# A change to a kernel

A Trainium2 kernel in raw Bass. Each change is traced through the code before it is run; then its result is given, and at the end why.

## The inputs

From the reference program:

~~~python
D_MODEL = 1024
BATCH = 1
SEQ = 1024
DEPTH = 1
HEAD_DIM = 64
N_ATTN_HEADS = 12
ATTN_WIDTH = N_ATTN_HEADS * HEAD_DIM
CONV_CHANNELS = D_MODEL // 4
MIX_WIDTH = ATTN_WIDTH + CONV_CHANNELS
IN_WIDTH = 3 * ATTN_WIDTH + 2 * CONV_CHANNELS
CONV_WIDTH = 31
DILATED_BRANCHES = ((128, 1), (512, 4), (2048, 16))
ATTN_BLOCK = 128
ROPE_THETA = 500000.0
ROPE_DIM = HEAD_DIM // 4
N_EXPERTS = 32
TOP_K = 4
D_FF = D_MODEL
SWIGLU_LIMIT = 7.0
SWIGLU_ALPHA = 1.702
MOE_BLOCK = 128
PLE_DIM = 256
NORM_EPS = 1e-6
kernel_name = "hymba_dilated_conformer_moe_ple_layer"
_drawn_inputs = setup_inputs
def setup_inputs(seed: int = 0) -> dict:
    key = jax.random.key(seed)
    ks = jax.random.split(key, 24)
    f32 = jnp.float32
    nrm = lambda k, shape, scale: jax.random.normal(k, shape, f32) * scale
    gain = lambda k, shape: 1.0 + 0.05 * jax.random.normal(k, shape, f32)
    x = jax.random.normal(ks[0], (BATCH, SEQ, D_MODEL), f32)
    p = jax.random.normal(ks[1], (DEPTH, BATCH, SEQ, PLE_DIM), f32)
    offsets = jax.random.randint(ks[2], (BATCH, 1), 0, 4096, dtype=jnp.int32)
    positions = offsets + jnp.arange(SEQ, dtype=jnp.int32)[None, :]
    return {
        "x": x,
        "p": p,
        "positions": positions,
        "g_mix_pre": gain(ks[3], (DEPTH, D_MODEL)),
        "w_in": nrm(ks[4], (DEPTH, D_MODEL, IN_WIDTH), D_MODEL ** -0.5),
        "w_dw": nrm(ks[5], (DEPTH, CONV_WIDTH, 1, CONV_CHANNELS), CONV_WIDTH ** -0.5),
        "b_dw": nrm(ks[6], (DEPTH, CONV_CHANNELS), 0.01),
        "g_conv_ln": gain(ks[7], (DEPTH, CONV_CHANNELS)),
        "b_conv_ln": nrm(ks[8], (DEPTH, CONV_CHANNELS), 0.01),
        "w_out": nrm(ks[9], (DEPTH, MIX_WIDTH, D_MODEL), MIX_WIDTH ** -0.5),
        "g_mix_post": gain(ks[10], (DEPTH, D_MODEL)),
        "g_ffn_pre": gain(ks[11], (DEPTH, D_MODEL)),
        "w_router": nrm(ks[12], (DEPTH, D_MODEL, N_EXPERTS), D_MODEL ** -0.5),
        "b_router": nrm(ks[13], (DEPTH, N_EXPERTS), 0.01),
        "w_gate_up": nrm(ks[14], (DEPTH, N_EXPERTS, D_MODEL, 2 * D_FF), D_MODEL ** -0.5),
        "b_gate_up": nrm(ks[15], (DEPTH, N_EXPERTS, 2 * D_FF), 0.01),
        "w_down": nrm(ks[16], (DEPTH, N_EXPERTS, D_FF, D_MODEL), D_FF ** -0.5),
        "b_down": nrm(ks[17], (DEPTH, N_EXPERTS, D_MODEL), 0.01),
        "g_ffn_post": gain(ks[18], (DEPTH, D_MODEL)),
        "w_ple": nrm(ks[19], (DEPTH, PLE_DIM, D_MODEL), PLE_DIM ** -0.5),
        "w_ple_gate": nrm(ks[20], (DEPTH, D_MODEL, D_MODEL), D_MODEL ** -0.5),
        "g_ple_post": gain(ks[21], (DEPTH, D_MODEL)),
    }
def setup_inputs(seed=0):
    import zlib
    import numpy as np
    out = dict(_drawn_inputs(seed))
    spreads = {}
    factors = {'b_gate_up': 8.0, 'b_down': 8.0}
    for name, (base, spread) in spreads.items():
        noise = np.random.default_rng([zlib.crc32(name.encode()), seed]).standard_normal(out[name].shape)
        drawn = base * np.exp(spread * noise) if base else spread * noise
        out[name] = __import__('jax').numpy.asarray(drawn.astype(out[name].dtype))
    for name, factor in factors.items():
        out[name] = (out[name] * factor).astype(out[name].dtype)
    return out
~~~

## The kernel

This version passes the check below. Parts that the changes do not touch are left out, as marked.

~~~python
from contextlib import ExitStack
import concourse.bass as bass
from concourse import mybir
P = 128
F32 = mybir.dt.float32
F32R = mybir.dt.float32r
I32 = mybir.dt.int32
U32 = mybir.dt.uint32
ALU = mybir.AluOpType
ACT = mybir.ActivationFunctionType
T = 1024
D = 1024
NT = T // P
KD = D // P
HEADS = 12
HD = 64
AW = HEADS * HD
PAIRS = HEADS // 2
CC = 256
TAPS = 31
TAPS_PER_PAIR = (TAPS - 1) // PAIRS
E = 32
# ... lines 23 to 30 left out
MAX_ITEMS = E + T * TOPK // (BLK + 1)
MAX_BLOCKS = E + T * TOPK // P
PIECES = 12
RAW = 6
# ... lines 35 to 47 left out
def layer(nc, x, p_in, positions, g_mix_pre, w_in, w_dw, b_dw, g_conv_ln, b_conv_ln, w_out, g_mix_post,
# ... lines 49 to 51 left out
    with outer:
        stack = [outer]
        def sb(name, shape, dt=F32):
            return stack[-1].enter_context(nc.sbuf_tensor(name, shape, dt))
        def sem(name):
            return outer.enter_context(nc.semaphore(name))
        bank = outer.enter_context(nc.psum_tensor("bank", [P, 8, 512], F32))
        def banks(b, n=1):
            return bank[:, b:b + n, :].rearrange("p b c -> p (b c)")
        h1_dram = nc.dram_tensor("h1_scratch", (T, D), F32, kind="Internal").ap()
        u2_dram = nc.dram_tensor("u2_scratch", (T, D), F32, kind="Internal").ap()
        list_dram = nc.dram_tensor("token_list", (E * T, 1), I32, kind="Internal").ap()
# ... lines 64 to 67 left out
        ident = cst[:, 0:128]
        rotm = cst[:, 128:256]
# ... lines 70 to 77 left out
        raw = sb("raw", [P, RAW, 4, 512])
        zeros = sb("zeros", [P, 256])
        pre = ExitStack()
        outer.enter_context(pre)
        stack.append(pre)
        xall = sb("xall", [P, NT, D])
        mixT = xall
        uT = sb("uT", [P, KD, T])
        mid = ExitStack()
        pre.enter_context(mid)
# ... lines 88 to 94 stand in the diff
        V = sb("V", [P, NT, P])
        S = [sb(f"S{i}", [P, T]) for i in range(3)]
        PT = [sb(f"PT{i}", [P, T]) for i in range(2)]
        mlog = sb("mlog", [P, T])
        cosT = sb("cosT", [P, T])
        sinT = sb("sinT", [P, T])
        glu = sb("glu", [P, 2, TAPS - 1 + T])
        conv = sb("conv", [P, 2, T])
        o_sb = sb("o_sb", [P, 2, P])
        stat = sb("stat", [P, 64])
# ... lines 105 to 111 stand in the diff
        stack.pop()
        mid.close()
        proj = ExitStack()
        pre.enter_context(proj)
        stack.append(proj)
        wout = uT[:, :, :]
        mixS = [sb(f"mixS{i}", [P, KD, P]) for i in range(2)]
        xr = [sb(f"xr{i}", [P, D]) for i in range(2)]
        h1 = [sb(f"h1_{i}", [P, D]) for i in range(2)]
        u2 = [sb(f"u2_{i}", [P, D]) for i in range(2)]
        u2T = sb("u2T", [P, KD, P])
# ... lines 123 to 125 left out
        wr = sb("wr", [P, KD, E])
# ... lines 127 to 142 left out
        zero_i = sb("zero_i", [P, E * T // P], I32)
# ... lines 144 to 147 left out
        first = sb("first", [P, E])
# ... lines 149 to 164 left out
        xhi = sb("xhi", [P, 2, KD, P], F32R)
        xlo = sb("xlo", [P, 2, KD, P], F32R)
        hhi = sb("hhi", [P, 2, KD, P], F32R)
        hlo = sb("hlo", [P, 2, KD, P], F32R)
# ... lines 169 to 182 left out
        wpg = raw[:, 0:4].rearrange("p a b c -> p (a b c)").rearrange("p (k n) -> p k n", k=KD)
        wpl = raw[:, 4].rearrange("p b c -> p (b c)").rearrange("p (k n) -> p k n", k=2)
# ... lines 185 to 188 left out
        h2T = sb("h2T", [P, KD, P])
# ... lines 190 to 197 left out
        stack.pop()
        fin.close()
        tick = sem("tick")
        cst_in = sem("cst_in")
        vec_in = sem("vec_in")
        zeros_set = sem("zeros_set")
        rows_zero = sem("rows_zero")
        taps_in = sem("taps_in")
# ... lines 206 to 212 stand in the diff
        x_rstd = sem("x_rstd")
        xn_ready = sem("xn_ready")
        xt_done = sem("xt_done")
        ut_ready = sem("ut_ready")
        glu_pad = sem("glu_pad")
        cproj_done = sem("cproj_done")
        sig_ready = sem("sig_ready")
        glu_ready = sem("glu_ready")
        conv_step = sem("conv_step")
        angle_step = sem("angle_step")
        trig_ready = sem("trig_ready")
        proj_done = sem("proj_done")
        raw_ready = sem("raw_ready")
        rot_done = sem("rot_done")
# ... lines 227 to 233 stand in the diff
        mask_done = sem("mask_done")
        negmax = sem("negmax")
        exp_done = sem("exp_done")
        pt_done = sem("pt_done")
        pt_act = sem("pt_act")
        pt_dve = sem("pt_dve")
        pv_done = sem("pv_done")
        rden_done = sem("rden_done")
        o_ready = sem("o_ready")
        ot_done = sem("ot_done")
        mix_ready = sem("mix_ready")
# ... lines 245 to 316 left out
        def read(eng, n, what):
            hi = {EXPERT: E - 1, ROW: E * T - BLK, TWO: 1, NTWO: MAX_ITEMS, LIVE: 1, BEFORE: MAX_ITEMS,
                  YROW: (MAX_BLOCKS - 2) * P}[what]
            return eng.value_load(tab[0:1, bass.ds(n * 8 + what, 1)], min_val=0, max_val=hi)
# ... lines 321 to 330 left out
        def expert_piece(sp, e, c, slot):
            dst = raw[:, slot]
            if c < 8:
                j, half = c // 2, c % 2
                rows = w_gate_up[0, bass.ds(e, 1), half * 512:half * 512 + 512, :].rearrange(
                    "e (k p) n -> p (e k) n", p=P)
                sp.dma_start(dst[:, :, 0:256], rows[:, :, j * 256:j * 256 + 256]).then_inc(raw_in[slot], 16)
                sp.dma_start(dst[:, :, 256:512],
                             rows[:, :, DFF + j * 256:DFF + j * 256 + 256]).then_inc(raw_in[slot], 16)
            else:
                dcol, half = (c - 8) % 2, (c - 8) // 2
                rows = w_down[0, bass.ds(e, 1), half * 512:half * 512 + 512, :].rearrange(
                    "e (k p) n -> p (e k) n", p=P)
                sp.dma_start(dst, rows[:, :, dcol * 512:dcol * 512 + 512]).then_inc(raw_in[slot], 16)
        def raw_value(n, c):
            first = 32
            second = 32 if c % RAW < 2 else 16
            return n * (first + second) + (first if c < RAW else first + second)
        def pool_fin(pool):
            def fetch5(i, s):
                t = 2 * i + s
                hold(pool, rsel_set, t + 1)
                for k in range(TOPK):
                    pool.indirect_dma_start(out=yg[s][:, k], out_offset=None, in_=y_dram,
                                            in_offset=bass.IndirectOffsetOnAxis(ap=rsel[:, s, k:k + 1], axis=0)
                                            ).then_inc(yg_in[s], 16)
            with pool.Fori(0, NT // 2) as i:
                fetch5(i, 0)
                fetch5(i, 1)
        def experts_pe(pe):
            pe.sem_inc(w_free, SPLIT)
            pe.wait_ge(bias_zero, 2)
            def turn_rows(b, k, before):
# ... lines 364 to 366 left out
                elif before is not None:
                    pe.wait_ge(xlo_ready[1], before)
                for j in range(KD):
                    mm = pe.transpose(banks(4, 2)[:, j * P:j * P + P], xg[:, b, j * P:j * P + P], ident)
                mm.then_inc(xt4_done[b], 1)
            def turn_hidden(b, j, k):
                pe.wait_ge(hid_ready[b], 4 * k + j + 1)
                pe.wait_ge(hlo_ready[b], 4 * k + j)
                for h in range(2):
                    mm = pe.transpose(banks(6 + b)[:, h * P:h * P + P], hid[:, b, j % 2, h * P:h * P + P], ident)
                mm.then_inc(ht_done[b], 1)
            def products(n, b, c, k):
                if c < 8:
                    q, half, stat_hi, stat_lo = c // 2, c % 2, xhi, xlo
                else:
                    q, half, stat_hi, stat_lo = 4 + (c - 8) % 2, (c - 8) // 2, hhi, hlo
                dst = banks(2 * b + q % 2)
                if half == 0:
# ... lines 385 to 393 left out
                    mm = pe.matmul(dst, one_r[:], bsp[:, q * 512:q * 512 + 512], start=True, stop=False)
                    if b == 0 and q in (3, 5):
                        mm.then_inc(bias_used[kind], 1)
# ... lines 397 to 399 left out
                for j in range(4):
                    if c == 9 and j == 2:
                        turn_hidden(b, 3, k)
                    kt = half * 4 + j
                    last = half == 1 and j == 3
                    pe.matmul(dst, stat_hi[:, b, kt], whi[:, s, j], start=False, stop=False)
                    pe.matmul(dst, stat_lo[:, b, kt], whi[:, s, j], start=False, stop=False)
                    mm = pe.matmul(dst, stat_hi[:, b, kt], wlo[:, s, j], start=False, stop=last)
                return mm
# ... lines 409 to 411 left out
            with pe.Fori(0, MAX_ITEMS) as n:
                with pe.If(read(pe, n, LIVE) > 0):
# ... lines 414 to 418 left out
                    for c in range(PIECES):
                        pe.wait_ge(lo_ready, PIECES * n + c + 1)
                        with pe.If(two > 0):
                            mm = products(n, 1, c, k1)
                            if c in (1, 3, 5, 7):
                                mm.then_inc(gu_done, 1)
                            if c in (10, 11):
                                mm.then_inc(y_done, 1)
                            if c in (3, 5, 7):
                                turn_hidden(1, (c - 3) // 2, k1)
                        mm = products(n, 0, c, n)
                        mm.then_inc(w_free, 1)
# ... lines 431 to 438 left out
            pe.transpose(banks(7)[:, 0:P], ident, ident).then_inc(stage4_end, 1)
            pe.wait_ge(stage4_end, 4)
        def out_pe(pe):
            pe.wait_ge(w5_in, 32)
            def turn5(i, s):
                t = 2 * i + s
                pe.wait_ge(ffn_dve, F5 * t + F5)
                for k in range(KD):
                    pe.transpose(banks(0, 2)[:, k * P:k * P + P], h2[s][:, k * P:k * P + P], ident)
                for k in range(2):
                    mm = pe.transpose(banks(2)[:, k * P:k * P + P], pt[s][:, k * P:k * P + P], ident)
                mm.then_inc(t5_done, 1)
                pe.wait_ge(t5_ready, 2 * t + 2)
                pe.wait_ge(ple_read, t)
                for half in range(2):
                    for k in range(KD):
                        pe.matmul(banks(4 + half), h2T[:, k], wpg[:, k, half * 512:half * 512 + 512],
                                  start=(k == 0), stop=(k == KD - 1))
                    for k in range(2):
                        mm = pe.matmul(banks(6 + half), pT[:, k], wpl[:, k, half * 512:half * 512 + 512],
                                       start=(k == 0), stop=(k == 1))
                mm.then_inc(g5_done, 1)
            with pe.Fori(0, NT // 2) as i:
                turn5(i, 0)
                turn5(i, 1)
        def act_fin(act):
            act.activation(ysb[:, 0, 0:1], ysb[:, 0, 1:2], ACT.Copy).then_inc(stage4_end, 1)
# ... lines 466 to 473 left out
            def columns5(i, s):
                act.wait_ge(t5_done, 2 * i + s + 1)
                act.activation(h2T[:].rearrange("p k n -> p (k n)"), banks(0, 2), ACT.Copy).then_inc(t5_ready, 1)
                act.activation(pT[:].rearrange("p k n -> p (k n)"), banks(2)[:, 0:2 * P], ACT.Copy).then_inc(t5_ready, 1)
# ... lines 478 to 495 left out
            with act.Fori(0, NT // 2 - 1) as i:
# ... lines 497 to 501 left out
        def experts_dve(dve):
            def split_lo(n, c):
                dve.wait_ge(hi_ready, PIECES * n + c + 1)
                dve.tensor_tensor(wlo[:, c % SPLIT], raw[:, c % RAW], whi[:, c % SPLIT].bitcast(F32),
# ... lines 506 to 540 left out
            with dve.Fori(0, MAX_ITEMS) as n:
# ... lines 542 to 572 left out
        def out_dve(dve):
            def pick(i, s):
                t = 2 * i + s
                dve.tensor_copy(rsel[:, s], row_of[:, bass.ds(t, 1)].rearrange("p t k -> p (t k)")).then_inc(rsel_set, 1)
            def ffn_part(i, s, following=True):
# ... lines 578 to 581 left out
                gt = gate[:, bass.ds(t, 1)].rearrange("p t k -> p (t k)")
# ... lines 583 to 588 left out
                if following:
# ... lines 590 to 625 left out
            def pair5(i, following=True):
                ffn_part(i, 1)
                ple_part(i, 0)
                ffn_part(i + 1, 0, following)
                ple_part(i, 1)
            with dve.Fori(0, NT // 2 - 2) as i:
                pair5(i)
            pair5(NT // 2 - 2, False)
            ffn_part(NT // 2 - 1, 1, False)
            ple_part(NT // 2 - 1, 0)
            ple_part(NT // 2 - 1, 1)
        @block.sync
        def _(sp):
            sp.dma_start(cst[:], consts).then_inc(cst_in, 16)
            sp.dma_start(xall[:], x[0].rearrange("(t p) d -> p t d", p=P)).then_inc(x_in, 16)
# ... lines 641 to 647 stand in the diff
                             b_gate_up[0, :, h * DFF:h * DFF + DFF].rearrange("e (j n) -> e j n", n=256)
                             ).then_inc(bias_raw_in, 16)
# ... lines 650 to 667 stand in the diff
            sp.dma_start(br[:], b_router[0].partition_broadcast(P)).then_inc(vec3_in, 16)
            sp.dma_start(gpost[:], g_mix_post[0].partition_broadcast(P)).then_inc(vec3_in, 16)
            sp.dma_start(gffn[:], g_ffn_pre[0].partition_broadcast(P)).then_inc(vec3_in, 16)
            for s in range(2):
                sp.dma_start(xr[s][:], x[0, s * P:s * P + P, :]).then_inc(xr_in[s], 16)
            sp.wait_ge(zero_set, 1)
            sp.dma_start(list_dram.rearrange("(p n) o -> p (n o)", p=P), zero_i[:]).then_inc(list_zero, 16)
            def store3(i, s):
                t = 2 * i + s
                sp.wait_ge(d3, D3 * t + 4)
                sp.dma_start(h1_dram[bass.ds(t * P, P), :], h1[s][:]).then_inc(h1_out[s], 16)
                sp.wait_ge(d3, D3 * t + 7)
                sp.dma_start(u2_dram[bass.ds(t * P, P), :], u2[s][:]).then_inc(u2_out[s], 16)
            with sp.Fori(0, NT // 2 - 1) as i:
                for s in range(2):
                    store3(i, s)
                    sp.dma_start(xr[s][:], x[0, bass.ds((2 * i + s + 2) * P, P), :]).then_inc(xr_in[s], 16)
# ... lines 685 to 695 left out
            def bias_rows(e, k):
                lo, hi = (0, 2 * DFF) if k == 0 else (2 * DFF, 3 * DFF)
                for part in range(2):
                    sp.dma_start(bsp[32 * part:32 * part + 1, lo:hi].bitcast(F32),
                                 bias_dram[bass.ds(e, 1), part, lo:hi]).then_inc(bias_in[k], 16)
# ... lines 701 to 703 left out
            with sp.Fori(0, MAX_ITEMS) as n:
# ... lines 705 to 723 left out
            def load5(i, s):
                t = 2 * i + s
                sp.dma_start(h2[s][:], h1_dram[bass.ds(t * P, P), :]).then_inc(h5_in[s], 16)
                sp.dma_start(pt[s][:], p_in[0, 0, bass.ds(t * P, P), :]).then_inc(h5_in[s], 16)
            def store5(i, s):
                t = 2 * i + s
                sp.wait_ge(ple_dve, L5 * t + L5)
                sp.dma_start(out[0, bass.ds(t * P, P), :], h2[s][:]).then_inc(out_dma[s], 16)
            load5(0, 0)
            load5(0, 1)
            with sp.Fori(0, NT // 2 - 1) as i:
# ... lines 735 to 743 left out
        def _(pool):
            pool.memset(zeros[:], 0.0).then_inc(zeros_set, 1)
            pool.memset(ones[:], 1.0).then_inc(ones_set, 1)
            pool.memset(glu[:, :, 0:TAPS - 1], 0.0).then_inc(glu_pad, 1)
            pool.dma_start(gpre[:], col(g_mix_pre[0], KD), allow_slow_non_contiguous=True).then_inc(vec_in, 16)
            pool.dma_start(S[0][:].bitcast(I32), positions[0].partition_broadcast(P)).then_inc(vec_in, 16)
            for k, v in enumerate((b_dw, g_conv_ln, b_conv_ln)):
                pool.dma_start(cvec[:, k], col(v[0], 2), allow_slow_non_contiguous=True).then_inc(taps_in, 16)
            for c in range(2):
                pool.dma_start(wdw[:, c], w_dw[0, :, 0, c * P:c * P + P].rearrange("k p -> p k"),
                               allow_slow_non_contiguous=True).then_inc(taps_in, 16)
# ... lines 755 to 763 stand in the diff
            pool.wait_ge(stage2_end, 4)
            pool.memset(zero_i[:], 0).then_inc(zero_set, 1)
            pool.wait_ge(list_zero, 16)
            with pool.Fori(0, NT) as t:
                hold(pool, d3, D3 * t + D3)
                for k in range(TOPK):
                    pool.indirect_dma_start(out=list_dram, out_offset=bass.IndirectOffsetOnAxis(
                        ap=row_i[:, k:k + 1], axis=0), in_=tid_i[:], in_offset=None).then_inc(ids_out, 16)
# ... lines 772 to 780 left out
            def fetch_rows(n, b, k):
                row = read(pool, n, ROW) + b * P
                pool.wait_ge(xt4_done[b], k)
                pool.dma_start(ids[:, b:b + 1], list_dram[bass.ds(row, P), :]).then_inc(ids_in[b], 16)
                hold(pool, ids_in[b], 16 * k + 16)
                pool.indirect_dma_start(out=xg[:, b], out_offset=None, in_=u2_dram,
                                        in_offset=bass.IndirectOffsetOnAxis(ap=ids[:, b:b + 1], axis=0)
# ... lines 788 to 793 left out
            with pool.Fori(0, MAX_ITEMS) as n:
# ... lines 795 to 801 left out
        def _(pe):
            pe.wait_ge(cst_in, 16)
            def turn_x(i, s):
# ... lines 805 to 807 left out
                for k in range(KD):
                    mm = pe.transpose(banks(2 * s, 2)[:, k * P:k * P + P], xn[s][:, k * P:k * P + P], ident)
                mm.then_inc(xt_done, 1)
            turn_x(0, 0)
            turn_x(0, 1)
            with pe.Fori(1, NT // 2) as i:
                turn_x(i, 0)
                turn_x(i, 1)
            def project(w, m, first_bank):
                for half in range(2):
                    for k in range(KD):
                        mm = pe.matmul(banks(first_bank + half), w(k, m), uT[:, k, half * 512:half * 512 + 512],
                                       start=(k == 0), stop=(k == KD - 1))
                return mm
            pe.wait_ge(ut_ready, NT)
            pe.wait_ge(wc_in, 16)
            for c in range(2):
# ... lines 825 to 831 stand in the diff
                    pe.wait_ge(mask_done, 16 * g + u - 1)
                n = (i + 1) * P
                r = slice(hd * HD, hd * HD + HD)
                for c in range(0, n, 512):
                    w = min(512, n - c)
                    mm = pe.matmul(banks(2 * (u % 2) + c // 512)[:, 0:w], qT[r, i * P:i * P + P], kT[r, c:c + w],
                                   start=True, stop=True)
                mm.then_inc(s_done, 1)
            def turn_probs(g, u):
                i = u // 2
                pe.wait_ge(exp_done, 16 * g + u + 1)
                if u >= 1:
                    pe.wait_ge(pt_act, 16 * g + u)
                if u >= 9:
                    pe.wait_ge(pt_dve, 8 * g + u - 8)
                for k in range(i + 1):
                    mm = pe.transpose(banks(4, 2)[:, k * P:k * P + P], S[u % 3][:, k * P:k * P + P], ident)
                mm.then_inc(pt_done, 1)
            def values(g, u):
                i, hd = u // 2, u % 2
                pe.wait_ge(pt_act, 16 * g + u + 1)
# ... lines 853 to 888 stand in the diff
                scores(g, 1)
# ... lines 890 to 903 stand in the diff
                    pe.wait_ge(mix_ready, NT * PAIRS)
                for half in range(2):
                    for c in range(2):
                        src = conv[:, c, half * 512:half * 512 + 512] if r == 0 else S[c][:, half * 512:half * 512 + 512]
                        mm = pe.matmul(banks(2 * r + half), ones[:], src, start=(c == 0), stop=(c == 1))
                mm.then_inc(ln_pe, 1)
            pe.transpose(banks(7)[:, 0:P], ident, ident).then_inc(stage2_end, 1)
            pe.wait_ge(stage2_end, 4)
            pe.wait_ge(wout_in, 16)
            pe.wait_ge(vec3_in, 64)
            def out_proj(i, s):
# ... lines 915 to 918 left out
                for half in range(2):
                    for k in range(KD):
                        mm = pe.matmul(banks(2 * s + half), mixS[s][:, k], wout[:, k, half * 512:half * 512 + 512],
                                       start=(k == 0), stop=(k == KD - 1))
                mm.then_inc(out_done, 1)
            def route(i, s):
                t = 2 * i + s
                pe.wait_ge(d3, D3 * t + 7)
                for k in range(KD):
                    mm = pe.transpose(banks(4, 2)[:, k * P:k * P + P], u2[s][:, k * P:k * P + P], ident)
                mm.then_inc(u2t_done, 1)
                pe.wait_ge(u2t_ready, t + 1)
                for k in range(KD):
                    mm = pe.matmul(banks(6)[:, 0:E], u2T[:, k], wr[:, k], start=(k == 0), stop=(k == KD - 1))
                mm.then_inc(logit_done, 1)
# ... lines 934 to 938 left out
            with pe.Fori(0, NT // 2 - 1) as i:
# ... lines 940 to 949 left out
            pe.transpose(banks(7)[:, 0:P], ident, ident).then_inc(stage3_end, 1)
# ... lines 951 to 955 left out
        def _(act):
            act.wait_ge(x_in, 16)
            with act.Fori(0, NT) as t:
                act.wait_ge(x_stat, t)
                act.activation(PT[0][:], xall[:, bass.ds(t, 1)].rearrange("p t d -> p (t d)"), ACT.Square,
                               accum_out=stat[:, bass.ds(t, 1)]).then_inc(x_stat, 1)
# ... lines 962 to 964 left out
            def scale_x(i, s, first=False):
                t = 2 * i + s
                if not first:
                    act.wait_ge(xt_done, t - 1)
                act.activation(xn[s][:], xall[:, bass.ds(t, 1)].rearrange("p t d -> p (t d)"), ACT.Copy,
                               scale=stat[:, bass.ds(8 + t, 1)]).then_inc(xn_ready, 1)
            scale_x(0, 0, True)
            scale_x(0, 1, True)
            with act.Fori(1, NT // 2) as i:
# ... lines 974 to 976 left out
            act.activation(bias_top.bitcast(F32R), bias_all, ACT.Copy).then_inc(bias_hi, 1)
            for c in range(2):
                act.wait_ge(cproj_done, c + 1)
                act.activation(PT[c][:], banks(4 * c + 2, 2), ACT.Sigmoid).then_inc(sig_ready, 1)
            act.wait_ge(angle_step, 16)
            act.activation(sinT[:], S[1][:], ACT.Sin).then_inc(trig_ready, 1)
            act.activation(cosT[:], S[2][:], ACT.Sin).then_inc(trig_ready, 1)
            act.wait_ge(zeros_set, 1)
# ... lines 985 to 1001 stand in the diff
                    act.activation(S[u % 3][:, 0:n], S[u % 3][:, 0:n], ACT.Exp, bias=stat[:, 32 + u % 4:33 + u % 4],
                                   accum_out=stat[:, 36 + u % 4:37 + u % 4]).then_inc(exp_done, 1)
                def probs(u):
                    n = min((u // 2 + 1) * P, 512)
                    act.wait_ge(pt_done, 16 * g + u + 1)
                    if u >= 2:
                        act.wait_ge(pv_done, 16 * g + u - 1)
                    act.activation(PT[u % 2][:, 0:n], banks(4)[:, 0:n], ACT.Copy).then_inc(pt_act, 1)
# ... lines 1010 to 1025 stand in the diff
            act.wait_ge(ln_dve, 5)
            act.activation(PT[0][:], PT[1][:], ACT.Sqrt).then_inc(ln_act, 1)
            for c in range(2):
                act.wait_ge(ln_dve, 7 + 2 * c)
                act.activation(S[c][:], conv[:, c], ACT.Sigmoid).then_inc(ln_act, 1)
            act.wait_ge(ln_act, 5)
            act.activation(PT[0][:, 0:1], PT[1][:, 0:1], ACT.Copy).then_inc(stage2_end, 1)
            act.wait_ge(stage2_end, 4)
            def stage_mix(i, s):
# ... lines 1035 to 1037 left out
                act.activation(mixS[s][:], mixT[:, :, bass.ds(t * P, P)], ACT.Copy).then_inc(stage_a, 1)
            def norms(i, s):
# ... lines 1040 to 1051 left out
                act.activation(u2T[:].rearrange("p k n -> p (k n)"), banks(4, 2), ACT.Copy).then_inc(u2t_ready, 1)
            stage_mix(0, 0)
            stage_mix(0, 1)
            with act.Fori(0, NT // 2 - 1) as i:
# ... lines 1056 to 1064 left out
            act.activation(junk3[:, 0:1], junk3[:, 1:2], ACT.Copy).then_inc(stage3_end, 1)
# ... lines 1066 to 1068 left out
            def split_hi(n, c):
                act.wait_ge(raw_in[c % RAW], raw_value(n, c))
                act.wait_ge(w_free, PIECES * n + c + 1)
                act.activation(whi[:, c % SPLIT], raw[:, c % RAW], ACT.Copy).then_inc(hi_ready, 1)
            def columns(b, k):
                act.wait_ge(xt4_done[b], k + 1)
                act.activation(xhi[:, b].rearrange("p k n -> p (k n)"), banks(4, 2), ACT.Copy).then_inc(xhi_ready[b], 1)
            def sigmoid(b, j, k):
                act.wait_ge(gat_ready[b], 4 * k + j + 1)
                act.activation(sig[:, b], gat[:, b], ACT.Sigmoid, scale=ALPHA).then_inc(sig_done[b], 1)
            def hidden(b, j, k):
                act.wait_ge(ht_done[b], 4 * k + j + 1)
                act.activation(hhi[:, b, 2 * j:2 * j + 2].rearrange("p k n -> p (k n)"), banks(6 + b)[:, 0:256],
                               ACT.Copy).then_inc(hhi_ready[b], 1)
            def rows_out(n, row, b, d, k):
# ... lines 1084 to 1089 left out
                act.activation(ysb[:, b, d * 512:d * 512 + 512], banks(2 * b + d), ACT.Copy).then_inc(y_used[b][d], 1)
                if d == 1:
                    act.wait_ge(y_used[b][1], k + 1)
                    act.dma_start(y_dram[bass.ds(row + b * P, P), :], ysb[:, b]).then_inc(y_out[b], 16)
# ... lines 1094 to 1098 left out
            with act.Fori(0, MAX_ITEMS) as n:
# ... lines 1100 to 1136 left out
        def _(dve):
# ... lines 1138 to 1143 left out
            def columns_x(i, s, last=False):
                t = 2 * i + s
                dve.wait_ge(xt_done, t + 1)
                dve.tensor_tensor(uT[:, :, bass.ds(t * P, P)],
                                  banks(2 * s, 2).rearrange("p (k n) -> p k n", k=KD),
                                  gpre[:].unsqueeze(2).to_broadcast([P, KD, P]), ALU.mult).then_inc(ut_ready, 1)
            with dve.Fori(0, NT // 2) as i:
# ... lines 1151 to 1153 left out
            pos, ang, rs, rc, kk = S[0], vT, S[1], S[2], qT
# ... lines 1155 to 1158 left out
            for turn, dst in ((0.0, rs), (0.25, rc)):
# ... lines 1160 to 1163 left out
                dve.scalar_tensor_tensor(out=dst[:], in0=kk[:], scalar=-C1, in1=ang[:], op0=ALU.mult,
                                         op1=ALU.add).then_inc(angle_step, 1)
                dve.wait_ge(angle_step, a.up())
                dve.scalar_tensor_tensor(out=dst[:], in0=kk[:], scalar=-C2, in1=dst[:], op0=ALU.mult,
                                         op1=ALU.add).then_inc(angle_step, 1)
                dve.wait_ge(angle_step, a.up())
                dve.scalar_tensor_tensor(out=dst[:], in0=kk[:], scalar=-C3, in1=dst[:], op0=ALU.mult,
                                         op1=ALU.add).then_inc(angle_step, 1)
                dve.wait_ge(angle_step, a.up())
                dve.tensor_scalar(dst[:], dst[:], turn * TWO_PI, PI_IN, ALU.add, ALU.min).then_inc(angle_step, 1)
# ... lines 1174 to 1178 left out
            dve.wait_ge(glu_pad, 1)
            dve.wait_ge(tables_in, 16)
            dve.wait_ge(taps_in, 80)
            for c in range(2):
                dve.wait_ge(sig_ready, c + 1)
                dve.tensor_tensor(glu[:, c, TAPS - 1:], banks(4 * c, 2), PT[c][:], ALU.mult).then_inc(glu_ready, 1)
            for c in range(2):
                dve.wait_ge(glu_ready, c + 1)
# ... lines 1187 to 1208 stand in the diff
                    dve.wait_ge(s_done, 16 * g + u + 1)
                    hold(dve, pt_done, 16 * g + max(u - 2, 0))
                    mx = stat[:, 40 + u % 4:41 + u % 4]
                    dve.tensor_tensor_reduce(out=S[u % 3][:, 0:n], in0=banks(2 * (u % 2), 2)[:, 0:n],
                                             in1=mlog[:, T - n:T], scale=1.0, scalar=NEG, op0=ALU.add, op1=ALU.max,
                                             accum_out=mx).then_inc(mask_done, 1)
                    dve.wait_ge(mask_done, 16 * g + u + 1)
                    dve.tensor_scalar(stat[:, 32 + u % 4:33 + u % 4], mx, -1.0, None, ALU.mult).then_inc(negmax, 1)
                def output(u):
# ... lines 1218 to 1221 left out
                    dve.wait_ge(rden_done, 16 * g + u + 1)
                    dve.wait_ge(pv_done, 16 * g + u + 1)
                    if i >= 2:
                        dve.wait_ge(ot_done, NT * g + i - 1)
                    dve.tensor_scalar(o_sb[:, i % 2, hd * HD:hd * HD + HD], banks(6)[:, 0:HD], rd, None,
                                      ALU.mult).then_inc(o_ready, 1)
                mask_max(0)
                mask_max(1)
# ... lines 1230 to 1235 stand in the diff
                        dve.wait_ge(pv_done, 16 * g + u - 1)
                        dve.tensor_copy(PT[u % 2][:, 512:n], banks(5)[:, 0:n - 512]).then_inc(pt_dve, 1)
                    if u >= 1:
                        output(u - 1)
                output(15)
            n = Count()
            dve.wait_ge(conv_step, 2 * TAPS)
            dve.tensor_copy(stat[:, 48:49], stat[:, 40:41]).then_inc(ln_dve, 1)
            n.up()
            dve.wait_ge(ln_pe, 1)
            for c in range(2):
                dve.scalar_tensor_tensor(out=conv[:, c], in0=banks(0, 2), scalar=-1.0 / CC, in1=conv[:, c],
# ... lines 1248 to 1255 left out
            for c in range(2):
                dve.tensor_tensor(conv[:, c], conv[:, c], PT[0][:], ALU.mult).then_inc(ln_dve, 1)
                dve.wait_ge(ln_dve, n.up())
                dve.tensor_scalar(conv[:, c], conv[:, c], cvec[:, 1, c:c + 1], cvec[:, 2, c:c + 1],
                                  ALU.mult, ALU.add).then_inc(ln_dve, 1)
                n.up()
            for c in range(2):
                dve.wait_ge(ln_act, 4 + c)
                dve.tensor_tensor(mixT[:, PAIRS + c], conv[:, c], S[c][:], ALU.mult).then_inc(ln_dve, 1)
                dve.wait_ge(ln_dve, n.up())
            dve.wait_ge(mix_ready, NT * PAIRS)
# ... lines 1267 to 1272 left out
            def tile3(i, s):
# ... lines 1274 to 1322 left out
                dve.scalar_tensor_tensor(out=rowf[:], in0=topf[:, 0:TOPK], scalar=float(T), in1=rank[:],
# ... lines 1324 to 1328 left out
                dve.tensor_copy(idx_all[:, bass.ds(t, 1)].rearrange("p t k -> p (t k)"), topf[:, 0:TOPK]).then_inc(d3, 1)
                n.up()
                dve.tensor_copy(rank_all[:, bass.ds(t, 1)].rearrange("p t k -> p (t k)"), rank[:]).then_inc(d3, 1)
# ... lines 1332 to 1334 left out
                dve.tensor_copy(top[:, bass.ds(t, 1)].rearrange("p t k -> p (t k)"), top8[:]).then_inc(d3, 1)
# ... lines 1336 to 1339 left out
                assert n.up() is not None and n.n == D3, n.n
            dve.tensor_copy(tid_f[:], pidx).then_inc(e3, 1)
            dve.wait_ge(e3, e.up())
            with dve.Fori(0, NT // 2) as i:
# ... lines 1344 to 1358 left out
            for q in range(2, T // P):
# ... lines 1360 to 1371 left out
            step(dve.tensor_tensor_reduce(out=hot[:, 2], in0=hot[:, 0], in1=hot[:, 1], scale=1.0, scalar=0.0,
                                          op0=ALU.mult, op1=ALU.add, accum_out=item[:, EXPERT:EXPERT + 1]))
            step(dve.tensor_tensor_reduce(out=hot[:, 2], in0=hot[:, 0], in1=npass[:], scale=1.0, scalar=0.0,
# ... lines 1375 to 1378 left out
            step(dve.tensor_tensor_reduce(out=hot[:, 2], in0=hot[:, 0], in1=cnt[:], scale=1.0, scalar=0.0,
                                          op0=ALU.mult, op1=ALU.add, accum_out=item[:, YROW:YROW + 1]))
            step(dve.tensor_tensor(item[:, YROW:YROW + 1], item[:, YROW:YROW + 1], item[:, START:START + 1], ALU.subtract))
            step(dve.scalar_tensor_tensor(out=item[:, ROW:ROW + 1], in0=item[:, EXPERT:EXPERT + 1], scalar=float(T),
# ... lines 1383 to 1388 left out
            step(dve.tensor_tensor(first[:], pref[:, cur, 1], nblk[:], ALU.subtract))
            step(dve.tensor_scalar(first[:], first[:], float(P), None, ALU.mult))
            step(dve.tensor_tensor_reduce(out=hot[:, 2], in0=hot[:, 0], in1=first[:], scale=1.0, scalar=0.0,
# ... lines 1392 to 1396 left out
            step(dve.tensor_tensor(hot_all[:], hot_all[:], first[:].unsqueeze(1).to_broadcast([P, NT * TOPK, E]),
# ... lines 1398 to 1418 left out
_ROPE_THETA, _ROPE_DIM = 500000.0, HD // 4
def _tables():
# ... lines 1421 to 1423 left out
    half = _ROPE_DIM // 2
    inv = (_ROPE_THETA ** (-np.arange(0, _ROPE_DIM, 2) / _ROPE_DIM)).astype(np.float32)
    for h in (0, HD):
        for d in range(half):
            c[h + half + d, 128 + h + d] = -1.0
            c[h + d, 128 + h + half + d] = 1.0
            c[h + d, 416] = c[h + half + d, 416] = inv[d]
# ... lines 1431 to 1434 left out
    dist = np.arange(P)[:, None] + (T - P) - np.arange(T)[None, :]
# ... lines 1436 to 1438 left out
def kernel(**inputs):
# ... lines 1440 to 1452 left out
    args.append(nc.dram_tensor("out_0_dram", (1, T, D), _mybir.dt.float32, kind="ExternalOutput").ap())
# ... lines 1454 to 1456 left out
~~~

## The check

Each version is built for the chip and then run in the instruction-level simulator with its race detector on. The run must end, and the outputs must be finite and agree with the reference within bounds. A version can fail by a data race, a semaphore race, a deadlock, NaN or inf, wrong values, a read of memory that it has not written, or a refusal by the build. The simulator fills memory that was never written with NaN and refuses most reads of bytes that still belong to an earlier tile.

## Change 1, to the kernel above

~~~diff
--- before.py
+++ after.py
@@ -88,7 +88,8 @@
         stack.append(mid)
         wqkv = sb("wqkv", [P, 3, KD, P])
         qraw = sb("qraw", [P, T])
-        rotc = sb("rotc", [P, T])
+        kraw = raw[:, 0, 0:2].rearrange("p b c -> p (b c)")
+        rotc = [sb("rotc", [P, T]), raw[:, 0, 2:4].rearrange("p b c -> p (b c)")]
         qT = sb("qT", [P, T])
         kT = sb("kT", [P, T])
         vT = sb("vT", [P, T])
@@ -105,7 +106,7 @@
         gpre = sb("gpre", [P, KD])
         wdw = sb("wdw", [P, 2, TAPS])
         cvec = sb("cvec", [P, 3, 2])
-        xn = [qraw, rotc]
+        xn = [qraw, rotc[0]]
         wconv = raw[:, 0:2].rearrange("p a b c -> p (a b c)").rearrange("p (k n) -> p k n", k=KD)
         bias_all = raw[:, 2:4].rearrange("p a b c -> p (a b c)")[0:E, 0:3 * D]
         bias_top = raw[:, 4:6].rearrange("p a b c -> p (a b c)")[0:E, 0:3 * D]
@@ -206,7 +207,7 @@
         x_in = sem("x_in")
         wc_in = sem("wc_in")
         tables_in = sem("tables_in")
-        wqkv_in = sem("wqkv_in")
+        wqkv_in = [sem(f"wqkv_in{m}") for m in range(3)]
         ones_set = sem("ones_set")
         x_stat = sem("x_stat")
         x_var = sem("x_var")
@@ -227,7 +228,6 @@
         cos_part = sem("cos_part")
         rot_step = sem("rot_step")
         qk_ready = sem("qk_ready")
-        vt_ready = sem("vt_ready")
         vtr_done = sem("vtr_done")
         v_ready = sem("v_ready")
         s_done = sem("s_done")
@@ -641,7 +641,7 @@
             sp.dma_start(wconv, w_in[0, :, 3 * AW:].rearrange("(k p) n -> p k n", p=P)).then_inc(wc_in, 16)
             for m in range(3):
                 sp.dma_start(wqkv[:, m], w_in[0, :, m * AW:m * AW + P].rearrange(
-                    "(k p) n -> p k n", p=P)).then_inc(wqkv_in, 16)
+                    "(k p) n -> p k n", p=P)).then_inc(wqkv_in[m], 16)
             sp.dma_start(mlog[:], mult_log).then_inc(tables_in, 16)
             for h in range(2):
                 sp.dma_start(bias_all[:, 0:2 * DFF].rearrange("e (j h n) -> e h j n", h=2, n=256)[:, h],
@@ -650,18 +650,18 @@
             sp.dma_start(bias_all[:, 2 * DFF:3 * DFF], b_down[0]).then_inc(bias_raw_in, 16)
             with sp.Fori(1, PAIRS) as g:
                 for m in range(3):
-                    sp.wait_ge(proj_done, 3 * g - 2 + m)
+                    sp.wait_ge(proj_done, 6 * g - 4 + 2 * m)
                     sp.dma_start(wqkv[:, m], w_in[0, :, bass.ds(m * AW + g * P, P)].rearrange(
-                        "(k p) n -> p k n", p=P)).then_inc(wqkv_in, 16)
+                        "(k p) n -> p k n", p=P)).then_inc(wqkv_in[m], 16)
             sp.wait_ge(bias_hi, 1)
             sp.dma_start(bias_dram[:, 0, :], bias_top).then_inc(bias_out, 16)
             sp.wait_ge(bias_lo, 1)
             sp.dma_start(bias_dram[:, 1, :], bias_all).then_inc(bias_out, 16)
             sp.wait_ge(bias_out, 32)
-            sp.wait_ge(cproj_done, 2)
+            sp.wait_ge(qk_ready, 2 * PAIRS)
             for c in range(RAW):
                 expert_piece(sp, 0, c, c)
-            sp.wait_ge(proj_done, 3 * PAIRS)
+            sp.wait_ge(proj_done, 6 * PAIRS)
             sp.dma_start(wout, w_out[0].rearrange("(k p) n -> p k n", p=P)).then_inc(wout_in, 16)
             sp.wait_ge(stage2_end, 4)
             sp.dma_start(wr[:], w_router[0].rearrange("(k p) n -> p k n", p=P)).then_inc(vec3_in, 16)
@@ -755,9 +755,9 @@
             pool.wait_ge(trig_ready, 2)
             with pool.Fori(0, PAIRS) as g:
                 for m in range(2):
-                    pool.wait_ge(raw_ready, 2 * g + m + 1)
-                    pool.wait_ge(qk_ready, 2 * g + m)
-                    pool.tensor_tensor(rotc[:], qraw[:], cosT[:], ALU.mult).then_inc(cos_part, 1)
+                    pool.wait_ge(raw_ready, 6 * g + 2 * m + 2)
+                    pool.wait_ge(qk_ready, 2 * g)
+                    pool.tensor_tensor(rotc[m][:], (qraw if m == 0 else kraw)[:], cosT[:], ALU.mult).then_inc(cos_part, 1)
             pool.wait_ge(qk_ready, 2 * PAIRS)
             pool.wait_ge(mix_ready, NT * PAIRS)
             pool.memset(o_sb[:, 0, 0:1], 0.0).then_inc(stage2_end, 1)
@@ -825,7 +825,6 @@
                 project(lambda k, m: wconv[:, k, m * P:m * P + P], c, 4 * c)
                 project(lambda k, m: wconv[:, k, m * P:m * P + P], 2 + c, 4 * c + 2).then_inc(cproj_done, 1)
             pe.wait_ge(glu_ready, 2)
-            pe.wait_ge(trig_ready, 2)
             def scores(g, u):
                 i, hd = u // 2, u % 2
                 if u >= 2:
@@ -853,36 +852,45 @@
                 if u >= 8:
                     pe.wait_ge(pt_dve, 8 * g + u - 7)
                 pe.wait_ge(o_ready, 16 * g + u)
+                pe.wait_ge(mix_ready, NT * g + max(min(u + 1, 15) // 2 - 1, 0))
                 for k in range(i + 1):
                     mm = pe.matmul(banks(6)[:, 0:HD], PT[u % 2][:, k * P:k * P + P], V[:, k, hd * HD:hd * HD + HD],
                                    start=(k == 0), stop=(k == i))
                 mm.then_inc(pv_done, 1)
             def turn_out(g, i):
-                pe.wait_ge(o_ready, 16 * g + 2 * i + 2)
+                pe.wait_ge(o_ready, 16 * g + min(2 * i + 3, 16))
                 pe.wait_ge(mix_ready, NT * g + i)
-                pe.transpose(banks(7)[:, 0:P], o_sb[:, i % 2], ident).then_inc(ot_done, 1)
-            with pe.Fori(0, PAIRS) as g:
-                for m in range(3):
-                    pe.wait_ge(wqkv_in, 48 * g + 48)
-                    if m == 2:
-                        pe.wait_ge(pt_act, 16 * g)
-                        pe.wait_ge(pt_dve, 8 * g)
-                    else:
-                        pe.wait_ge(mask_done, 16 * g)
-                    project(lambda k, m: wqkv[:, m, k, :], m, 2 * m).then_inc(proj_done, 1)
-                pe.wait_ge(o_ready, 16 * g)
-                pe.wait_ge(mix_ready, NT * g)
+                pe.transpose(banks(6)[:, P:2 * P], o_sb[:, i % 2], ident).then_inc(ot_done, 1)
+            def project_part(g, first, last, bank=None):
+                for x in range(first, last):
+                    group, k = x // KD, x % KD
+                    m, half = group // 2, group % 2
+                    if k == 0:
+                        if half == 0:
+                            pe.wait_ge(wqkv_in[m], 16 * g + 16)
+                        if bank is None:
+                            pe.wait_ge(raw_ready, 6 * g + group)
+                    mm = pe.matmul(banks(7 if bank is None else group), wqkv[:, m, k, :],
+                                   uT[:, k, half * 512:half * 512 + 512], start=(k == 0), stop=(k == KD - 1))
+                    if k == KD - 1:
+                        mm.then_inc(proj_done, 1)
+            def pair_pe(g, following):
+                pe.wait_ge(mask_done, 16 * g)
+                pe.wait_ge(pt_act, 16 * g)
+                pe.wait_ge(pt_dve, 8 * g)
                 for m in range(2):
-                    pe.wait_ge(raw_ready, 2 * g + m + 1)
-                    b = 6 if m == 0 else 0
+                    pe.wait_ge(raw_ready, 6 * g + 2 * m + 2)
                     for half in range(2):
-                        mm = pe.matmul(banks(b + half), rotm, qraw[:, half * 512:half * 512 + 512],
+                        mm = pe.matmul(banks(2 * m + half), rotm,
+                                       (qraw if m == 0 else kraw)[:, half * 512:half * 512 + 512],
                                        start=True, stop=True)
                     mm.then_inc(rot_done, 1)
-                pe.wait_ge(vt_ready, g + 1)
+                pe.wait_ge(raw_ready, 6 * g + 6)
                 for k in range(NT):
-                    mm = pe.transpose(banks(2, 2)[:, k * P:k * P + P], vT[:, k * P:k * P + P], ident)
+                    mm = pe.transpose(banks(4, 2)[:, k * P:k * P + P], vT[:, k * P:k * P + P], ident)
                 mm.then_inc(vtr_done, 1)
+                if following:
+                    project_part(g + 1, 0, KD)
                 pe.wait_ge(qk_ready, 2 * g + 2)
                 pe.wait_ge(v_ready, g + 1)
                 scores(g, 0)
@@ -890,14 +898,23 @@
                 for u in range(16):
                     if u + 2 < 16:
                         scores(g, u + 2)
+                    if u >= 4 and u % 2 == 0:
+                        turn_out(g, u // 2 - 2)
                     turn_probs(g, u)
+                    x = KD + 5 * (u // 2) + 3 * (u % 2)
+                    if following:
+                        project_part(g + 1, x, x + 1)
                     if u >= 1:
                         values(g, u - 1)
-                    if u >= 4 and u % 2 == 0:
-                        turn_out(g, u // 2 - 2)
+                    if following:
+                        project_part(g + 1, x + 1, x + (3 if u % 2 == 0 else 2))
                 values(g, 15)
                 turn_out(g, 6)
                 turn_out(g, 7)
+            project_part(0, 0, 6 * KD, 0)
+            with pe.Fori(0, PAIRS - 1) as g:
+                pair_pe(g, True)
+            pair_pe(PAIRS - 1, False)
             for r in range(2):
                 pe.wait_ge(ln_dve, 1) if r == 0 else pe.wait_ge(ln_act, 2)
                 if r == 0:
@@ -985,17 +1002,17 @@
             reps = MAX_BLOCKS * D // 256
             act.dma_start(y_dram.rearrange("(p r) (c n) -> p (r c) n", p=P, n=256),
                           zeros[:].unsqueeze(1).to_broadcast([P, reps, 256])).then_inc(rows_zero, 16)
-            with act.Fori(0, PAIRS) as g:
-                for m in range(2):
-                    act.wait_ge(proj_done, 3 * g + m + 1)
-                    act.wait_ge(qk_ready, 2 * g + m)
-                    act.activation(qraw[:], banks(2 * m, 2), ACT.Copy,
-                                   scale=HD ** -0.5 if m == 0 else 1.0).then_inc(raw_ready, 1)
-                    if m == 0:
-                        act.wait_ge(proj_done, 3 * g + 3)
-                        act.activation(vT[:], banks(4, 2), ACT.Copy).then_inc(vt_ready, 1)
+            def take(g, group, bank=7):
+                m, half = group // 2, group % 2
+                act.wait_ge(proj_done, 6 * g + group + 1)
+                act.activation((qraw, kraw, vT)[m][:, half * 512:half * 512 + 512], banks(bank), ACT.Copy,
+                               scale=HD ** -0.5 if m == 0 else 1.0).then_inc(raw_ready, 1)
+            def pair_act(g, following):
                 act.wait_ge(vtr_done, g + 1)
-                act.activation(V[:].rearrange("p t c -> p (t c)"), banks(2, 2), ACT.Copy).then_inc(v_ready, 1)
+                act.activation(V[:].rearrange("p t c -> p (t c)"), banks(4, 2), ACT.Copy).then_inc(v_ready, 1)
+                act.wait_ge(qk_ready, 2 * g + 2)
+                if following:
+                    take(g + 1, 0)
                 def exp(u):
                     n = (u // 2 + 1) * P
                     act.wait_ge(negmax, 16 * g + u + 1)
@@ -1010,16 +1027,25 @@
                 def mix(i):
                     act.wait_ge(ot_done, NT * g + i + 1)
                     act.activation(mixT[:, bass.ds(g, 1), i * P:i * P + P].rearrange("p g n -> p (g n)"),
-                                   banks(7)[:, 0:P], ACT.Copy).then_inc(mix_ready, 1)
+                                   banks(6)[:, P:2 * P], ACT.Copy).then_inc(mix_ready, 1)
                 exp(0)
                 for u in range(16):
                     if u + 1 < 16:
                         exp(u + 1)
-                    probs(u)
                     if u >= 4 and u % 2 == 0:
                         mix(u // 2 - 2)
+                    probs(u)
+                    x = KD + 5 * (u // 2) + 3 * (u % 2)
+                    for group in range(1, 6):
+                        if following and x <= group * KD + KD - 1 < x + (3 if u % 2 == 0 else 2):
+                            take(g + 1, group)
                 mix(6)
                 mix(7)
+            for group in range(6):
+                take(0, group, group)
+            with act.Fori(0, PAIRS - 1) as g:
+                pair_act(g, True)
+            pair_act(PAIRS - 1, False)
             act.wait_ge(ln_dve, 3)
             for c in range(2):
                 act.activation(S[c][:], conv[:, c], ACT.Square).then_inc(ln_act, 1)
@@ -1187,22 +1213,20 @@
                 dve.tensor_scalar(conv[:, c], glu[:, c, TAPS - 1:], wdw[:, c, TAPS - 1:TAPS], cvec[:, 0, c:c + 1],
                                   ALU.mult, ALU.add).then_inc(conv_step, 1)
             with dve.Fori(0, PAIRS) as g:
-                for j in range(TAPS_PER_PAIR):
-                    for c in range(2):
-                        dve.wait_ge(conv_step, 2 * TAPS_PER_PAIR * g + 2 * j + c + 1)
-                        tap = TAPS_PER_PAIR * g + j
-                        dve.scalar_tensor_tensor(out=conv[:, c], in0=glu[:, c, bass.ds(tap, T)],
-                                                 scalar=wdw[:, c, bass.ds(tap, 1)], in1=conv[:, c],
-                                                 op0=ALU.mult, op1=ALU.add).then_inc(conv_step, 1)
                 for m in range(2):
                     dst = qT if m == 0 else kT
-                    b = 6 if m == 0 else 0
                     dve.wait_ge(rot_done, 2 * g + m + 1)
                     dve.wait_ge(trig_ready, 2)
-                    dve.tensor_tensor(dst[:], banks(b, 2), sinT[:], ALU.mult).then_inc(rot_step, 1)
+                    dve.tensor_tensor(dst[:], banks(2 * m, 2), sinT[:], ALU.mult).then_inc(rot_step, 1)
                     dve.wait_ge(rot_step, 2 * g + m + 1)
                     dve.wait_ge(cos_part, 2 * g + m + 1)
-                    dve.tensor_tensor(dst[:], dst[:], rotc[:], ALU.add).then_inc(qk_ready, 1)
+                    dve.tensor_tensor(dst[:], dst[:], rotc[m][:], ALU.add).then_inc(qk_ready, 1)
+                def tap(j, c):
+                    dve.wait_ge(conv_step, 2 * TAPS_PER_PAIR * g + 2 * j + c + 1)
+                    at = TAPS_PER_PAIR * g + j
+                    dve.scalar_tensor_tensor(out=conv[:, c], in0=glu[:, c, bass.ds(at, T)],
+                                             scalar=wdw[:, c, bass.ds(at, 1)], in1=conv[:, c],
+                                             op0=ALU.mult, op1=ALU.add).then_inc(conv_step, 1)
                 def mask_max(u):
                     i = u // 2
                     n = (i + 1) * P
@@ -1230,6 +1254,8 @@
                 for u in range(16):
                     if u + 2 < 16:
                         mask_max(u + 2)
+                    if u < 2 * TAPS_PER_PAIR:
+                        tap(u // 2, u % 2)
                     if u >= 8:
                         n = (u // 2 + 1) * P
                         dve.wait_ge(pt_done, 16 * g + u + 1)
~~~

### Trace

1. The diff, hunk by hunk.
 - Buffers: `kraw` is raw slot 0 columns 0:1024 and `rotc[1]` is slot 0 columns 1024:2048; `xn` keeps `rotc[0]`.
 - Semaphores: `wqkv_in` becomes three; `vt_ready` goes.
 - Sync: weight reloads wait on `proj_done` counted six a pair; expert preload waits on `qk_ready` 12; `wout` waits on `proj_done` 36.
 - Pool: the cosine products use both raw buffers and both `rotc`.
 - PE: the `trig_ready` wait goes; `values` gains a `mix_ready` wait; `turn_out` moves from bank 7 to bank 6 columns 128:256 with a new `o_ready` count; projection of the next pair is spread over the 16 steps in bank 7; rotations go to banks 0-3 and the V transposes to 4-5.
 - ACT: `take` replaces the old evacuations; `mix` reads bank 6 and moves before `probs`.
 - DVE: conv taps move into the u loop; rotation reads `banks(2 * m, 2)`.

2. Aliases in raw. Does `kraw` overwrite live `wconv` (slots 0 and 1)? Its first write is `take(0, 2, 2)`, after `proj_done` 3, which PE issues after all conv matmuls; the Trainium skill's TensorE page states that matmuls complete in program order. `rotc[1]` is written only after `raw_ready` 4. The bias views start at slot 2. Expert pieces load after `qk_ready` 12, which follows the last read of `kraw` and `rotc[1]`. Sound.

3. Removed `trig_ready` wait on PE. `vT` and `qT` were angle scratch. ACT writes `vT` in `take(0, 4, 4)`, behind its own `act.wait_ge(angle_step, 16)`; DVE keeps `dve.wait_ge(trig_ready, 2)` before writing `qT` and, later, S. Pool also keeps the wait before using `cosT`. Covered.

4. Weight reload. Sync waits `6 * g - 4 + 2 * m`: g=1 gives 2, 4, 6; g=5 gives 26, 28, 30. Each is the end of both halves of matrix m of pair g-1. PE waits `wqkv_in[m]` at 16g+16, one load per pair on that semaphore, and the next load cannot be issued until the products after that wait finish. Sound.

5. Projection schedule. `x = KD + 5 * (u // 2) + 3 * (u % 2)`: u=0 gives 8-10, u=1 gives 11-12, u=6 gives 23-25, u=15 gives 46-47, so 40 products follow the first 8 and reach 48. Group ends 15, 23, 31, 39, 47 fall in u=2, 6, 9, 12, 15. Can PE and ACT block each other? At u=6, product 23 ends group 2 and 24 needs `raw_ready` from `take(g+1, 2)`, which ACT issues after `probs(6)`. That needs `turn_probs(6)` and `values(4)`, both already issued. At u=9 and u=12 the same holds. The opening `project_part(g + 1, 0, KD)` needs `raw_ready` 6g+6, already met. No cycle.

6. Buffers overwritten by `take`. `qraw` and `kraw` of pair g are read by Pool and PE; ACT waits `qk_ready` 2g+2 before any take of g+1, and that count follows both `cos_part` and `rot_done`. `vT` is guarded by `vtr_done` g+1. `V` is written after `vtr_done`, which follows the previous pair's value matmuls on PE.

7. Banks at pair start. For g=0, rotation m writes banks 2m and 2m+1 after `raw_ready` 2 and 4, when those banks have been taken; the V transposes write 4-5 after 6. For g=1 the waits `mask_done` 16, `pt_act` 16 and `pt_dve` 8 free banks 0-5. Bank 7 is rewritten per group only after the previous `raw_ready`. Pool writes `rotc` after `qk_ready` 2g. Nothing unguarded here.

8. Bank 6 now holds both the value products (columns 0:64) and the output transposes (128:256). The Trainium skill's PSUM page says that any two different engines among TensorE, ScalarE and VectorE on one bank and quadrant collide even at disjoint columns, so every PE write must be ordered against the DVE read in `output` and the ACT read in `mix`. First `values` against `mix`: `turn_out(0)` is issued at u=4, followed by `values(3)`, which waits `mix_ready` 8g+1. `values(5)` waits 2, `values(13)` waits 6, `values(15)` waits 6, and pair g+1's `values(0)` waits 8g+8. All ordered.

9. Now `turn_out` against `output`. Line: `pe.wait_ge(o_ready, 16 * g + min(2 * i + 3, 16))`. For i=0 at u=4, values 0 to 2 have been issued, and 3 outputs are awaited: right. For i=5 at u=14, values up to 12 have been issued and 13 are awaited: right. Is the end of the pair the same? There the order is `values(g, 15)`, `turn_out(g, 6)`, `turn_out(g, 7)`. For i=6 the count is min(15, 16) = 15, yet 16 value products have been issued. The 16th output, `output(15)`, reads `banks(6)[:, 0:HD]` as soon as `pv_done` reaches 16g+16.

10. Is there another edge? `values(15)` itself already waited `o_ready` 16g+15, so that wait adds nothing. The second wait, `mix_ready` NT*g+6, concerns `mix(5)`, issued by ACT at u=14 and independent of `output(15)`. In the other direction, `output(15)` waits `ot_done` NT*g+6, the transpose of i=5, not i=6. So `turn_out(6)` writing bank 6 and DVE's `tensor_scalar` reading bank 6 are unordered on all 128 partitions. PE issues the transpose directly behind `values(15)`, the same instruction that releases DVE, so they fall close together. ACT's `mix(6)` also reads bank 6 after `ot_done` 8g+7, unordered with `output(15)`. `turn_out(7)` awaits 16 and is right.

11. Earlier code kept the transposes in bank 7, where `turn_out(6)` and `output(15)` touched different banks; the move created the overlap. It recurs in every pair, g=0 first.

12. Conv taps: u from 0 to 9 gives j 0-4 and c 0-1, ten taps a pair, each waiting `10g + 2j + c + 1`, the count of the old loop. `glu` reads keep their bounds. No fault.

13. Weighing. The aliases, counts and schedule agree. Open are the PE write of `turn_out(g, 6)` and the ACT read of `mix(6)`, each against the DVE read of `output(15)` in bank 6, with the order missing at every pair's end; the bytes are disjoint, so the failure rests on bank-level checking, which the chip's collision rule supports. The forecast is a PSUM bank conflict reported as a data race.

Verdict before the run: it fails with a data race (chance of passing: 20 in 100).

### Result

The version failed with a data race.

~~~text
PsumBankConflict: PSUM bank conflict (core 0): DVE READ(bank) and the earlier PE WRITE(bank) both use PSUM bank 6, partitions 0-31, and nothing orders them: the earlier instruction is PE instruction #411 and engine DVE is only synchronized with PE instructions through #410.
Prior Instruction I-1477 :  PE Matmult wait:S[mix_ready]>=R[PE_tmp_1407] out=[dt.float32@bank_set+3200:[[4096, 128], [1, 128]]] in=[dt.float32@cst_set:[[424, 128], [1, 128]], dt.float32@o_sb_set:[[256, 128], [1, 128]]] start_tensor_calc=True stop_tensor_calc=True is_transpose=True tile_size=(128, 128) tile_position=(0, 0)  update:S[ot_done]++1
Current Instruction I-4421 : DVE TensorScalarPtr wait:S[ot_done]>=R[DVE_tmp_4412] out=[dt.float32@o_sb_set+192:[[256, 128], [1, 64]]] in=[dt.float32@bank_set+3072:[[4096, 128], [1, 64]], dt.float32@stat_set+47:[[64, 128], [1, 1]]] op0=AluOpType.mult reverse0=False op1=AluOpType.bypass reverse1=False apply_transpose=False is_tensor_scalar_addr=False is_scalar_tensor_tensor=False is_tensor_tensor_scan=False negate_second_output=False  update:S[o_ready]++1
~~~

## Trying a fix

Steps 9 and 10 found this. The message's PE #411 writes `bank_set+3200` from `o_sb` half 0, so it is `turn_out(g, 6)`. The DVE read of `bank_set+3072` into `o_sb_set+192` is `output(15)`, ordered only through #410, the end of `values(15)`.

~~~diff
--- before.py
+++ after.py
@@ -859,5 +859,5 @@
                 mm.then_inc(pv_done, 1)
             def turn_out(g, i):
-                pe.wait_ge(o_ready, 16 * g + min(2 * i + 3, 16))
+                pe.wait_ge(o_ready, 16 * g + (16 if i >= 6 else 2 * i + 3))
                 pe.wait_ge(mix_ready, NT * g + i)
                 pe.transpose(banks(6)[:, P:2 * P], o_sb[:, i % 2], ident).then_inc(ot_done, 1)
~~~

For i=6 the transpose now waits for all 16 outputs, so `output(15)` has left bank 6 before PE writes it and before `mix(6)` reads it. No cycle arises: `output(15)` needs only `values(15)` and `ot_done` 8g+6, both issued earlier. For i up to 5 the count 2i+3 equals the value products issued. The remaining risk is a second fault that this early stop hid, in later pairs or in left-out lines. Chance of passing: 88 in 100.

The patched version passed the check.

The pass confirms that tying `turn_out(g, 6)` to the sixteenth output removes the bank 6 conflict, and no second fault showed; the patched version was not run on a chip. It cures the fault. The forecast says `output(15)` "needs only `values(15)` and `ot_done` 8g+6"; it also waits for `rden_done` 16g+16. The line that raises that count is left out of the listing, so for that wait the absence of a cycle rests on the pass. The other `turn_out` counts need no mending.

## Why change 1 failed

The deciding rule is in the Trainium skill's PSUM page: two engines must not use one bank and quadrant at once, even at disjoint columns. The simulator's message likewise names the bank and a range of partitions, not the columns.

Before the change the transposes went to bank 7, so `turn_out(g, 6)` and `output(15)` never shared a bank, and no wait between them was needed.

A chip would be harmed if the two overlap: the page records the error and wrong reads. The overlap itself is not run.

The trace in hindsight. Step 9 decided it by comparing the awaited count with the value products already issued, and step 10 closed the other edges.

Step 13's doubt, that the failure "rests on bank-level checking", is settled: the message objects to disjoint columns of bank 6. Step 10 also named `mix(6)` against `output(15)`, two reads of bank 6. The patched version lacks that overlap, because `mix(6)` follows the i=6 transpose, which now follows `output(15)`. The pass agrees with the closures in steps 2 to 8 and 12 as far as the simulator goes.

To carry over. When a PSUM result is moved into a bank that another engine still reads or writes in the same quadrant, compare each wait count with the number of producers already issued at that point, especially at the loop's tail, where the steady-state offset no longer holds.
